# A change to a kernel

A Trainium2 kernel in Tile. Each change is traced through the code before it is run; then its result is given, and at the end why.

## The inputs

From the reference program:

~~~python
D_MODEL = 2048
BATCH = 1
SEQ = 512
DEPTH = 1
GRID_W = 64
N_MIXERS = 2
N_NA_LAYERS = (DEPTH + N_MIXERS - 1) // N_MIXERS
N_MLA_LAYERS = DEPTH // N_MIXERS
RMS_EPS = 1e-6
NA_HEADS = 16
NA_HEAD_DIM = 128
NA_WIDTH = NA_HEADS * NA_HEAD_DIM
NA_KH_MAX = 8
NA_KW = 16
MLA_HEADS = 16
Q_LORA_RANK = 512
KV_LORA_RANK = 512
QK_NOPE_DIM = 128
QK_ROPE_DIM = 64
QK_HEAD_DIM = QK_NOPE_DIM + QK_ROPE_DIM
V_HEAD_DIM = 128
MLA_WIDTH = MLA_HEADS * V_HEAD_DIM
MLA_IN_DIM = Q_LORA_RANK + KV_LORA_RANK + QK_ROPE_DIM + MLA_WIDTH
ROPE_THETA = 10000.0
Q_BLOCK = 128
kernel_name = "hybrid_na_mla_sandwich_encoder"
_drawn_inputs = setup_inputs
def setup_inputs(seed: int = 0) -> dict:
    key = jax.random.key(seed)
    ks = jax.random.split(key, 13)
    def w(k, shape, fan_in):
        return jax.random.normal(k, shape, jnp.float32) * fan_in ** -0.5
    def gain(k, shape):
        return 1.0 + 0.05 * jax.random.normal(k, shape, jnp.float32)
    return {
        "x": jax.random.normal(ks[0], (BATCH, SEQ, D_MODEL), jnp.float32),
        "norm_pre": gain(ks[1], (DEPTH, D_MODEL)),
        "norm_post": gain(ks[2], (DEPTH, D_MODEL)),
        "na_w_in": w(ks[3], (N_NA_LAYERS, D_MODEL, 4 * NA_WIDTH), D_MODEL),
        "na_rpb": 0.1 * jax.random.normal(ks[4], (N_NA_LAYERS, NA_HEADS, 2 * NA_KH_MAX - 1, 2 * NA_KW - 1), jnp.float32),
        "na_w_out": w(ks[5], (N_NA_LAYERS, NA_WIDTH, D_MODEL), NA_WIDTH),
        "mla_w_in": w(ks[6], (N_MLA_LAYERS, D_MODEL, MLA_IN_DIM), D_MODEL),
        "mla_q_norm": gain(ks[7], (N_MLA_LAYERS, Q_LORA_RANK)),
        "mla_w_q_b": w(ks[8], (N_MLA_LAYERS, Q_LORA_RANK, MLA_HEADS * QK_HEAD_DIM), Q_LORA_RANK),
        "mla_kv_norm": gain(ks[9], (N_MLA_LAYERS, KV_LORA_RANK)),
        "mla_w_kv_b": w(ks[10], (N_MLA_LAYERS, KV_LORA_RANK, MLA_HEADS * (QK_NOPE_DIM + V_HEAD_DIM)), KV_LORA_RANK),
        "mla_w_out": w(ks[11], (N_MLA_LAYERS, MLA_WIDTH, D_MODEL), MLA_WIDTH),
    }
def setup_inputs(seed=0):
    import zlib
    import numpy as np
    out = dict(_drawn_inputs(seed))
    spreads = {}
    factors = {}
    for name, (base, spread) in spreads.items():
        noise = np.random.default_rng([zlib.crc32(name.encode()), seed]).standard_normal(out[name].shape)
        drawn = base * np.exp(spread * noise) if base else spread * noise
        out[name] = jnp.asarray(drawn.astype(out[name].dtype))
    for name, factor in factors.items():
        out[name] = (out[name] * factor).astype(out[name].dtype)
    return out
~~~

## The kernel

This version passes the check below. Lines that stand in the diff are not repeated here, as marked.

~~~python
from contextlib import ExitStack
import numpy as np
import concourse.bass as bass
import concourse.tile as tile
from concourse import mybir
from concourse._compat import with_exitstack
from concourse.masks import make_identity
F32 = mybir.dt.float32
F32R = mybir.dt.float32r
AF = mybir.ActivationFunctionType
ALU = mybir.AluOpType
P = 128
D = 2048
L = 512
GRID_W = 64
ROWS = L // GRID_W
HEADS = 16
HD = 128
KW = 16
KT = D // P
# ... lines 21 to 189 stand in the diff
                scalar=-3.0e38,
# ... lines 191 to 217 stand in the diff
            (2, 1, 0, o[:, P : 3 * P]),
            (1, 0, 1, o[:, 0 : 2 * P]),
# ... lines 220 to 226 stand in the diff
                if j == 0:
# ... lines 228 to 393 stand in the diff
            lo = min(max(col - KW // 2, 0), GRID_W - KW)
# ... lines 395 to 402 stand in the diff
    x2 = np.asarray(x).reshape(L, D)
# ... lines 404 to 415 stand in the diff
        "x": x2,
# ... lines 417 to 423 stand in the diff
    feeds = {k: np.ascontiguousarray(v) for k, v in feeds.items()}
    nc = bacc.Bacc("TRN2", target_bir_lowering=False, num_devices=1)
    aps = {k: nc.dram_tensor(f"in_{k}", v.shape, mybir.dt.from_np(v.dtype), kind="ExternalInput").ap() for k, v in feeds.items()}
    out = nc.dram_tensor("out", (L, D), F32, kind="ExternalOutput").ap()
    with tile.TileContext(nc) as tc:
        na_block(tc, *(aps[k] for k in ("xT", "x", "gpre", "gpost", "w_in", "w_out", "rpb", "mask")), out)
    r = run_bass_kernel_spmd(nc, [{f"in_{k}": v for k, v in feeds.items()}], core_ids=[0])
    return r.results[0]["out"].reshape(1, L, D)
~~~

## The check

Each version is built for the chip and then run in the instruction-level simulator with its race detector on. The run must end, and the outputs must be finite and agree with the reference within bounds. A version can fail by a data race, a semaphore race, a deadlock, NaN or inf, wrong values, a read of memory that it has not written, or a refusal by the build. The simulator fills memory that was never written with NaN and refuses most reads of bytes that still belong to an earlier tile. Tile gives a tile its slot at its first write; tiles of one tag take their slots in the order in which the code first writes them, while other ready work may be reordered; a deadlock over slots is found when the kernel is built.

## Change 1, to the kernel above

~~~diff
--- before.py
+++ after.py
@@ -21,169 +21,328 @@
 EPS = 1e-6
 SCALE = HD ** -0.5
 NEG = -1.0e30
-CK = 2
 TBL = 48
-NBIG = 26
 WARM = 8
 SHIFT = P // 2
-STEPS = (
-    (("q", 0), ("k", 0), ("z", 0), ("q", 1)),
-    None,
-    (("k", 1), ("z", 1), ("q", 2), ("k", 2)),
-    (("z", 2), ("q", 3), ("k", 3), ("z", 3)),
-)
+NSTEP = HEADS // 2
+NPASS = 7
+KH = KT // 2
+SLOTS = NPASS * KH
+A11, S1, A12, N2, A22, N4, N3 = range(NPASS)
+B11, B12, B21, B22 = range(4)
+NRAW = 4
+AHEAD = 2
 @with_exitstack
 def na_block(ctx: ExitStack, tc: tile.TileContext, xT, x, gpre, gpost, w_in, w_out, rpb, mask, out):
     nc = tc.nc
     PSUM = bass.MemoryType.PSUM
     cp = ctx.enter_context(tc.tile_pool(name="cp", bufs=1))
     wp = ctx.enter_context(tc.tile_pool(name="wp", bufs=3))
-    hp = ctx.enter_context(tc.tile_pool(name="hp", bufs=KT))
-    ap = ctx.enter_context(tc.tile_pool(name="ap", bufs=2))
-    sp = ctx.enter_context(tc.tile_pool(name="sp", bufs=2))
+    ag = ctx.enter_context(tc.tile_pool(name="ag", bufs=1))
+    ap = ctx.enter_context(tc.tile_pool(name="ap", bufs=4))
+    sp = ctx.enter_context(tc.tile_pool(name="sp", bufs=1))
     pm = ctx.enter_context(tc.tile_pool(name="pm", bufs=1, space=PSUM))
-    px = ctx.enter_context(tc.tile_pool(name="px", bufs=1, space=PSUM))
-    def big(name, dt=F32):
-        return ap.tile([P, L], dt, tag="big", name=name, bufs=NBIG)
+    px = ctx.enter_context(tc.tile_pool(name="px", bufs=2, space=PSUM))
+    dp = ctx.enter_context(tc.tile_pool(name="dp", bufs=1, space=bass.MemoryType.DRAM))
+    def small(tag, name, dt=F32):
+        return ap.tile([P, L], dt, tag=tag, name=name)
+    def pair(name):
+        return ap.tile([P, 2, L], F32, tag="c", name=name, bufs=6)
+    halves = {}
+    def pair_half(i):
+        if i % 2 == 0:
+            halves[i] = pair(f"yg{i}")
+        return halves[i - i % 2][:, i % 2, :]
     gcol = cp.tile([P, KT], F32, name="gcol")
     nc.scalar.dma_start(gcol, gpre)
     nc.scalar.preload_act_table_set("exp_and_others")
-    ones = cp.tile([P, P], F32, name="ones")
-    nc.vector.memset(ones, 1.0)
+    ident = cp.tile([P, P], F32, name="ident")
+    make_identity(nc, ident)
     warm = px.tile([P, P], F32, tag="T", name="warm")
     for i in range(WARM):
-        nc.tensor.matmul(warm, ones, ones, start=True, stop=True)
-    def load_bias(h):
-        raw = sp.tile([P, 7 * TBL + 32], F32, tag="braw", name=f"braw{h}", bufs=1)
-        src = bass.AP(rpb.tensor, rpb.offset + h * 15 * TBL, [[1, 16], [TBL, 8], [1, 7 * TBL + 32]])
-        nc.sync.dma_start(raw, src)
-        bm = sp.tile([P, 3, 256], F32, tag="bm", name=f"bm{h}")
-        rev = bass.AP(raw.tensor, raw.offset + 7 * TBL + 31, [raw.ap[0], [-1, 32], [-TBL, 8]])
-        for i in range(3):
-            nc.vector.tensor_tensor(
-                bm[:, i, :].rearrange("p (a b) -> p a b", b=8),
-                rev,
-                mask_sb[:, i, :].rearrange("p (a b) -> p a b", b=8),
-                ALU.add,
-            )
-        return bm
-    def load_w(src, n, name):
-        raw = wp.tile([P, CK, L], F32, tag="raw", name=f"raw_{name}")
-        nc.sync.dma_start(raw[:, :n, :], src)
-        return raw
-    def split_w(raw, n, name):
-        hi = wp.tile([P, CK, L], F32R, tag="hi", name=f"hi_{name}")
-        lo = wp.tile([P, CK, L], F32R, tag="lo", name=f"lo_{name}")
-        nc.scalar.copy(hi[:, :n, :], raw[:, :n, :])
-        nc.vector.tensor_tensor(lo[:, :n, :], raw[:, :n, :], hi[:, :n, :].bitcast(F32), ALU.subtract)
-        return hi, lo
-    def split(src, name, alloc=None):
-        alloc = alloc or (lambda nm: big(nm, F32R))
-        hi, lo = alloc(f"{name}h"), alloc(f"{name}l")
+        nc.tensor.matmul(warm, ident, ident, start=True, stop=True)
+    mhalf = cp.tile([P, 4], F32, name="mhalf")
+    nc.gpsimd.memset(mhalf, -0.5)
+    mask_sb = cp.tile([P, 3, 32], F32, name="mask_sb")
+    edge = {}
+    for i, zero in ((0, slice(0, 64)), (3, slice(192, 256))):
+        edge[i] = cp.tile([P, 256], F32, name=f"edge{i}")
+        nc.gpsimd.memset(edge[i][:, zero], 0.0)
+    rc = cp.tile([P, 4], F32, name="rc")
+    part = cp.tile([P, 4, 4], F32, name="part")
+    ms = cp.tile([P, 4], F32, name="ms")
+    A = {(k, o): ag.tile([P, 2, 256], F32R, tag=f"a{k}_{o}", name=f"a{k}_{o}") for k in range(KH) for o in range(NPASS)}
+    T = [cp.tile([P, L], F32, name=f"t{k}") for k in range(KH)]
+    def load_t(step, q, k):
+        nc.sync.dma_start(T[k], w_in[step, q, k])
+    def add_t(step, q, k):
+        nc.gpsimd.dma_start(T[k], w_in[step, q, k], accum_op=ALU.add)
+    X = {}
+    def load_x(k, half):
+        kk, late = k % KH, k >= KH
+        if k not in X:
+            if late:
+                X[k] = small("v" if kk < 4 else "z", f"x{k}")
+            elif kk < 4:
+                X[k] = small("qk", f"x{k}")
+            else:
+                if kk % 2 == 0:
+                    X["c", kk] = pair(f"x{k}")
+                X[k] = X["c", kk - kk % 2][:, kk % 2, :]
+        hs = slice(256 * half, 256 * half + 256)
+        nc.sync.dma_start(X[k][:, hs], xT[k][:, hs])
+    def scale_x(k, half):
+        t = X[k][:, 256 * half : 256 * half + 256]
+        nc.scalar.activation(t, t, AF.Copy, scale=gcol[:, k : k + 1])
+        return t
+    def split_a(src, k, o):
+        hi, lo = A[k, o][:, 0, :], A[k, o][:, 1, :]
         nc.scalar.copy(hi, src)
         nc.vector.tensor_tensor(lo, src, hi.bitcast(F32), ALU.subtract)
+    def prep_a(o, k):
+        x0, x1 = (X.get(k), X.get(k + KH))
+        h0, h1 = slice(0, 256), slice(256, 512)
+        if o == A11:
+            split_a(scale_x(k, 0), k, o)
+        elif o == S1:
+            a, b = scale_x(k, 1), scale_x(k + KH, 1)
+            s = sp.tile([P, 256], F32, tag=f"p{1 + k % 2}", name=f"s1_{k}")
+            nc.vector.tensor_tensor(s, a, b, ALU.subtract)
+            split_a(s, k, o)
+        elif o == A12:
+            split_a(scale_x(k + KH, 0), k, o)
+            nc.vector.tensor_tensor(x0[:, h1], x0[:, h0], x0[:, h1], ALU.subtract)
+        elif o == N2:
+            nc.vector.tensor_tensor(x0[:, h0], x1[:, h1], x0[:, h1], ALU.add)
+            split_a(x0[:, h0], k, o)
+        elif o == A22:
+            split_a(x1[:, h1], k, o)
+        elif o == N4:
+            nc.vector.tensor_tensor(x0[:, h0], x1[:, h0], x0[:, h0], ALU.subtract)
+            split_a(x0[:, h0], k, o)
+        else:
+            split_a(x0[:, h1], k, o)
+    x_v = x.rearrange("(r c) d -> c r d", c=GRID_W)
+    out_v = out.rearrange("(r c) d -> c r d", c=GRID_W)
+    def square_x(i):
+        j, n = divmod(i, 4)
+        ns = slice(n * L, (n + 1) * L)
+        t = sp.tile([P, L], F32, tag=("bm", "braw")[i % 2], name=f"sq{i}")
+        if j == 0:
+            nc.sync.dma_start(t[0:64, :], x_v[56:64, :, ns])
+            nc.sync.dma_start(t[64:128, :], x_v[0:8, :, ns])
+        else:
+            nc.sync.dma_start(t, x_v[16 * j - 8 : 16 * j + 8, :, ns])
+        return lambda: nc.scalar.activation(t, t, AF.Square, accum_out=part[:, j, n : n + 1])
+    def rstd():
+        nc.vector.reduce_sum(ms, part, axis=mybir.AxisListType.X)
+        nc.vector.tensor_scalar(ms, ms, 1.0 / D, EPS, ALU.mult, ALU.add)
+        nc.gpsimd.tensor_tensor(rc, ms, mhalf, ALU.pow)
+    NIN = NSTEP * SLOTS
+    NOUT = 4 * KT
+    N = NIN + NOUT
+    def where(m):
+        return m // SLOTS, m % SLOTS // KH, m % KH
+    def is_raw(m):
+        return m >= NIN or where(m)[1] in (2, 5)
+    raws, at_prep = {}, {}
+    seq = [m for m in range(N) if is_raw(m)]
+    for i, m in enumerate(seq):
+        e = max(m - 6, seq[i - NRAW] if i >= NRAW else 0)
+        at_prep.setdefault(e, []).append(m)
+    def load_raw(m):
+        raws[m] = wp.tile([P, L], F32, tag="raw", name=f"raw{m}", bufs=NRAW)
+        if m < NIN:
+            step, p, k = where(m)
+            src = w_in[step, B21 if p == 2 else B22, k]
+        else:
+            n, k = divmod(m - NIN, KT)
+            src = w_out[n, k]
+        nc.sync.dma_start(raws[m], src)
+    W = {}
+    def prep(m):
+        if m < NIN:
+            step, p, k = where(m)
+            if step == 0:
+                prep_a(p, k)
+        src = raws.pop(m) if is_raw(m) else T[k]
+        hi = wp.tile([P, L], F32R, tag="hi", name=f"hi{m}")
+        lo = wp.tile([P, L], F32R, tag="lo", name=f"lo{m}")
+        nc.scalar.copy(hi, src)
+        nc.vector.tensor_tensor(lo, src, hi.bitcast(F32), ALU.subtract)
+        W[m] = (hi, lo)
+        if m < NIN:
+            if p == 0:
+                add_t(step, B12, k)
+            elif p == 1:
+                add_t(step, B22, k)
+            elif p == 3:
+                add_t(step, B21, k)
+            elif p == 4:
+                load_t(step, B12, k)
+                add_t(step, B22, k)
+            elif p == 6 and step + 1 < NSTEP:
+                load_t(step + 1, B11, k)
+        for r in at_prep.get(m, ()):
+            load_raw(r)
+    U, C = {}, {}
+    def chain(p):
+        return "XYXYZYZ"[p]
+    def mm_in(m):
+        step, p, k = where(m)
+        c = chain(p)
+        if p in (0, 1, 4) and k == 0:
+            b = (step + (c == "Y")) % 2
+            U[c] = [pm.tile([P, L], F32, tag=f"u{2 * b + s}", name=f"u{step}{c}{s}") for s in range(2)]
+        hi, lo = W.pop(m)
+        a = A[k, p]
+        ops = [(a[:, i, s * P : (s + 1) * P], w, s) for i, w in ((0, hi), (1, hi), (0, lo)) for s in range(2)]
+        if k == KH - 1:
+            ops.sort(key=lambda op: op[2])
+        seen = set()
+        for n, (l, r, s) in enumerate(ops):
+            nc.tensor.matmul(
+                U[c][s],
+                l,
+                r,
+                start=p in (0, 1, 4) and k == 0 and s not in seen,
+                stop=k == KH - 1 and n in (2, 5),
+                skip_group_check=True,
+            )
+            seen.add(s)
+        if k == KH - 1:
+            combine(step, p)
+    def combine(step, p):
+        u = U[chain(p)]
+        c = C.setdefault(step, {})
+        if p == 0:
+            c["12"] = pair(f"s1_{step}")
+            for s in range(2):
+                nc.scalar.copy(c["12"][:, s, :], u[s])
+        elif p == 1:
+            c["21"] = pair(f"s5_{step}")
+            for s in range(2):
+                nc.scalar.copy(c["21"][:, s, :], u[s])
+        elif p == 2:
+            c["11"] = pair(f"c11_{step}")
+            for s in range(2):
+                if step:
+                    nc.scalar.activation(c["11"][:, s, :], u[s], AF.Copy, scale=rc[:, s : s + 1])
+                else:
+                    nc.scalar.copy(c["11"][:, s, :], u[s])
+        elif p == 3:
+            c["22"] = pair(f"e_{step}")
+            for s in range(2):
+                nc.vector.tensor_tensor(c["22"][:, s, :], u[s], c["12"][:, s, :], ALU.subtract)
+            nc.vector.tensor_tensor(c["21"], c["22"], c["21"], ALU.subtract)
+        elif p == 4:
+            for s in range(2):
+                nc.vector.tensor_tensor(c["22"][:, s, :], u[s], c["22"][:, s, :], ALU.add)
+        elif p == 5:
+            for s in range(2):
+                nc.vector.tensor_tensor(c["12"][:, s, :], u[s], c["12"][:, s, :], ALU.subtract)
+            for s in range(2):
+                if step == 0:
+                    scale_c(c["11"], s, 0)
+                scale_c(c["12"], s, 0)
+        else:
+            for s in range(2):
+                nc.vector.tensor_tensor(c["21"][:, s, :], u[s], c["21"][:, s, :], ALU.subtract)
+                nc.vector.tensor_tensor(c["22"][:, s, :], c["22"][:, s, :], u[s], ALU.subtract)
+            for s in range(2):
+                scale_c(c["21"], s, 2)
+            for s in range(2):
+                scale_c(c["22"], s, 2)
+    def scale_c(t, s, j):
+        nc.scalar.activation(t[:, s, :], t[:, s, :], AF.Copy, scale=rc[:, j + s : j + s + 1])
+    T_of, q_of, k_of, z_of, v_of, bm_of, s_of, p_of, pt_of, col_of, g_of = ({} for _ in range(11))
+    graw = dp.tile([HEADS, P, L], F32, name="graw")
+    def split_v(pr, half):
+        src = C[pr][("12", "22")[half]][:, :, 0:256]
+        hi = ap.tile([P, 2, 256], F32R, tag="v", name=f"vh{pr}_{half}")
+        lo = ap.tile([P, 2, 256], F32R, tag="v", name=f"vl{pr}_{half}")
+        nc.scalar.copy(hi, src)
+        nc.vector.tensor_tensor(lo, src, hi.bitcast(F32), ALU.subtract)
+        v_of[pr, half] = (hi, lo)
+    def turn(h, kind):
+        pr, b = divmod(h, 2)
+        cols, at = (("12", "22"), 256 + b * P) if kind == "z" else (("11", "21"), 2 * b * P + (kind == "k") * P)
+        t = px.tile([P, L], F32, tag="T", name=f"t{kind}{h}")
+        for j in range(4):
+            src = C[pr][cols[j // 2]][:, j % 2, at : at + P]
+            if j:
+                dst = t[:, j * P - SHIFT : (j + 1) * P - SHIFT]
+            else:
+                dst = bass.AP(t.tensor, t.offset + L - SHIFT, [t.ap[0], [SHIFT - L, 2], [1, SHIFT]])
+            nc.tensor.transpose(dst, src, ident)
+        T_of[h, kind] = t
+    def split_q(h):
+        t = T_of.pop((h, "q"))
+        hi, lo = small("qk", f"q{h}h", F32R), small("qk", f"q{h}l", F32R)
+        nc.scalar.activation(hi, t, AF.Copy, scale=SCALE)
+        nc.vector.scalar_tensor_tensor(lo, t, SCALE, hi.bitcast(F32), ALU.mult, ALU.subtract)
+        q_of[h] = (hi, lo)
+    def split(t, name):
+        hi, lo = small("qk", f"{name}h", F32R), small("qk", f"{name}l", F32R)
+        nc.scalar.copy(hi, t)
+        nc.vector.tensor_tensor(lo, t, hi.bitcast(F32), ALU.subtract)
         return hi, lo
-    def mm3(o, a, b, start, stop):
-        ah, al = a
-        bh, bl = b
-        nc.tensor.matmul(o, ah, bh, start=start, stop=False)
-        nc.tensor.matmul(o, ah, bl, start=False, stop=False)
-        nc.tensor.matmul(o, al, bh, start=False, stop=stop)
-    xr, hT = {}, {}
-    def load_x(k, eng):
-        xr[k] = big(f"xr{k}")
-        eng.dma_start(xr[k], xT[k])
-    def take_x(k):
-        hi = hp.tile([P, L], F32R, tag="hi", name=f"hth{k}")
-        lo = hp.tile([P, L], F32R, tag="lo", name=f"htl{k}")
-        nc.scalar.activation(hi, xr[k], AF.Copy, scale=gcol[:, k : k + 1])
-        nc.vector.scalar_tensor_tensor(
-            lo, xr[k], gcol[:, k : k + 1], hi.bitcast(F32), ALU.mult, ALU.subtract
+    def split_k(h):
+        k_of[h] = split(T_of.pop((h, "k")), f"k{h}")
+    def gate0(h):
+        t = T_of[h, "z"]
+        a, m = small("z", f"za{h}"), small("z", f"zm{h}")
+        nc.scalar.activation(a, t, AF.Abs)
+        nc.scalar.activation(m, t, AF.Relu, scale=-1.0)
+        z_of[h] = (a, m)
+    def gate1(h):
+        a, m = z_of[h]
+        nc.scalar.activation(a, a, AF.Tanh, scale=0.5)
+        nc.scalar.activation(m, m, AF.Exp, scale=-1.0)
+    def gate2(h):
+        a, m = z_of[h]
+        nc.vector.scalar_tensor_tensor(a, a, 1.0, m, ALU.add, ALU.mult)
+        nc.vector.tensor_tensor(m, T_of.pop((h, "z")), a, ALU.mult)
+        z_of[h] = m
+    def load_bias(h):
+        raw = sp.tile([P, L], F32, tag="braw", name=f"braw{h}")
+        src = bass.AP(rpb.tensor, rpb.offset + h * 15 * TBL, [[1, 16], [TBL, 8], [1, 7 * TBL + 32]])
+        nc.sync.dma_start(raw[:, 0 : 7 * TBL + 32], src)
+        bm_of[h] = (raw, sp.tile([P, 3, 256], F32, tag="bm", name=f"bm{h}"))
+    def bias(h, i):
+        raw, bm = bm_of[h]
+        rev = bass.AP(raw.tensor, raw.offset + 7 * TBL + 31, [raw.ap[0], [-1, 32], [-TBL, 8]])
+        nc.vector.tensor_tensor(
+            bm[:, i, :].rearrange("p (a b) -> p a b", b=8),
+            rev,
+            mask_sb[:, i, :].unsqueeze(2).to_broadcast([P, 32, 8]),
+            ALU.add,
         )
-        hT[k] = (hi, lo)
-    def square_x(k):
-        nc.scalar.activation(xr[k], xr[k], AF.Square)
-        if k:
-            nc.gpsimd.tensor_tensor(xr[0], xr[0], xr[k], ALU.add)
-    rstd_b = cp.tile([P, L], F32, name="rstd_b")
-    rc = cp.tile([P, 4], F32, name="rc")
-    def rstd_columns():
-        acc = xr[0]
-        pc = px.tile([P, 4], F32, tag="T", name="pc")
-        for t in range(4):
-            nc.tensor.matmul(pc[:, t : t + 1], acc[:, t * P : (t + 1) * P], ones[:, 0:1], start=True, stop=True)
-        ms = cp.tile([P, 4], F32, name="ms")
-        nc.vector.tensor_scalar(ms, pc, 1.0 / D, EPS, ALU.mult, ALU.add)
-        nc.gpsimd.tensor_tensor(rc, ms, mhalf, ALU.pow)
-    def rstd_rows():
-        dg = big("dg")
-        for t in range(4):
-            nc.vector.tensor_scalar(dg[:, t * P : (t + 1) * P], ident, rc[:, t : t + 1], None, ALU.mult)
-        pb = px.tile([P, L], F32, tag="O", name="pb")
-        nc.tensor.matmul(pb, ones, dg, start=True, stop=True)
-        nc.scalar.copy(rstd_b, pb)
-    q_of, k_of, z_of, bm_of, s_of, p_of, pt_of, g_of = ({} for _ in range(8))
-    v_of = {}
-    def evac(kind, ps, h):
-        t = big(f"{kind}{h}")
-        for dst, src in ((slice(0, L - SHIFT), slice(SHIFT, L)), (slice(L - SHIFT, L), slice(0, SHIFT))):
-            if kind == "q":
-                nc.vector.scalar_tensor_tensor(t[:, dst], ps[:, src], SCALE, rstd_b[:, src], ALU.mult, ALU.mult)
-            else:
-                nc.vector.tensor_tensor(t[:, dst], ps[:, src], rstd_b[:, src], ALU.mult)
-        if kind == "q":
-            q_of[h] = split(t, f"q{h}")
-        elif kind == "k":
-            k_of[h] = split(t, f"k{h}")
-        else:
-            z_of[h] = t
-    def evac_v(ps, j, grp):
-        hi, lo = big(f"v{grp}_{j}h", F32R), big(f"v{grp}_{j}l", F32R)
-        s = rc[:, j : j + 1]
-        nc.scalar.activation(hi, ps, AF.Copy, scale=s)
-        nc.vector.scalar_tensor_tensor(lo, ps, s, hi.bitcast(F32), ALU.mult, ALU.subtract)
-        v_of[grp, j] = (hi, lo)
-    def gate(h):
-        z = z_of[h]
-        e = big(f"e{h}")
-        nc.scalar.activation(e, z, AF.Exp, scale=-1.0)
-        nc.vector.tensor_scalar(e, e, 1.0, None, ALU.add)
-        nc.vector.reciprocal(e, e)
-        nc.vector.tensor_tensor(z, z, e, ALU.mult)
     WIN = {0: (0, 64), 1: (64, 256), 2: (192, 0), 3: (256, 192)}
     VALID = {0: (64, 256), 1: (0, 256), 2: (0, 256), 3: (0, 192)}
-    def scores(h):
+    def scores(h, a):
         qh, ql = q_of[h]
         kh, kl = k_of[h]
-        for a, order in ((0, (0, 1)), (1, (3, 2))):
-            s = px.tile([P, L], F32, tag="S", name=f"s{h}_{a}", bufs=2)
-            for i in order:
-                tok, col = WIN[i]
-                mm3(
-                    s[:, col : col + 256],
-                    (qh[:, i * P : (i + 1) * P], ql[:, i * P : (i + 1) * P]),
-                    (kh[:, tok : tok + 256], kl[:, tok : tok + 256]),
-                    True,
-                    True,
+        s = px.tile([P, L], F32, tag="S", name=f"s{h}_{a}")
+        for i in ((0, 1), (3, 2))[a]:
+            tok, col = WIN[i]
+            for n, (l, r) in enumerate(((qh, kh), (qh, kl), (ql, kh))):
+                nc.tensor.matmul(
+                    s[:, col : col + 256], l[:, i * P : (i + 1) * P], r[:, tok : tok + 256], start=n == 0, stop=n == 2
                 )
-            s_of[h, a] = s
-    def softmax(h):
-        bm = bm_of[h]
-        mx = sp.tile([P, 4], F32, tag="mx", name=f"mx{h}")
-        sm = sp.tile([P, 4], F32, tag="sm", name=f"sm{h}")
-        nm = sp.tile([P, 4], F32, tag="nm", name=f"nm{h}")
-        rs = sp.tile([P, 4], F32, tag="rs", name=f"rs{h}")
-        for i in (0, 1, 3, 2):
+        s_of[h, a] = s
+    def add_bias(h, a):
+        if a == 0:
+            col_of[h] = [sp.tile([P, 4], F32, tag=t, name=f"{t}{h}") for t in ("mx", "sm", "nm", "rs")]
+        mx, _, nm, _ = col_of[h]
+        for i in ((0, 1), (3, 2))[a]:
             lo, hi = VALID[i]
             base = 256 * (i % 2)
-            if i in (0, 3):
-                p = edge[i]
-            else:
-                p = sp.tile([P, 256], F32, tag=f"p{i}", name=f"p{h}_{i}")
+            p = edge[i] if i in (0, 3) else sp.tile([P, 256], F32, tag=f"p{i}", name=f"p{h}_{i}")
             nc.vector.tensor_tensor_reduce(
                 out=p[:, lo:hi],
-                in0=s_of[h, i // 2][:, base + lo : base + hi],
-                in1=bm[:, (0, 1, 1, 2)[i], lo:hi],
+                in0=s_of[h, a][:, base + lo : base + hi],
+                in1=bm_of[h][1][:, (0, 1, 1, 2)[i], lo:hi],
                 op0=ALU.add,
                 op1=ALU.max,
                 scale=1.0,
@@ -191,27 +350,33 @@
                 accum_out=mx[:, i : i + 1],
             )
             p_of[h, i] = p
-        nc.vector.tensor_scalar(nm, mx, -1.0, None, ALU.mult)
-        for i in (0, 1, 3, 2):
+        c = slice(2 * a, 2 * a + 2)
+        nc.vector.tensor_scalar(nm[:, c], mx[:, c], -1.0, None, ALU.mult)
+    def exps(h, a):
+        _, sm, nm, rs = col_of[h]
+        for i in ((0, 1), (3, 2))[a]:
             lo, hi = VALID[i]
-            p = p_of[h, i]
-            nc.scalar.activation(
-                p[:, lo:hi], p[:, lo:hi], AF.Exp, bias=nm[:, i : i + 1], accum_out=sm[:, i : i + 1]
-            )
-        nc.vector.reciprocal(rs, sm)
-        for i in (0, 1, 3, 2):
+            p = p_of[h, i][:, lo:hi]
+            nc.scalar.activation(p, p, AF.Exp, bias=nm[:, i : i + 1], accum_out=sm[:, i : i + 1])
+        c = slice(2 * a, 2 * a + 2)
+        nc.vector.reciprocal(rs[:, c], sm[:, c])
+    def norm(h, a):
+        rs = col_of[h][3]
+        for i in ((0, 1), (3, 2))[a]:
             lo, hi = VALID[i]
-            p = p_of[h, i]
-            nc.vector.tensor_scalar(p[:, lo:hi], p[:, lo:hi], rs[:, i : i + 1], None, ALU.mult)
-    def p_tiles(h, a):
+            p = p_of[h, i][:, lo:hi]
+            nc.scalar.activation(p, p, AF.Copy, scale=rs[:, i : i + 1])
+    def turn_p(h, a):
         src = (((0, 0), (3, 1), (0, 1), (1, 0)), ((1, 1), (2, 0), (2, 1), (3, 0)))[a]
-        pt = px.tile([P, L], F32, tag="T", name=f"pt{h}_{a}")
+        t = px.tile([P, L], F32, tag="T", name=f"pt{h}_{a}")
         for j, (i, half) in enumerate(src):
-            p = p_of[h, i]
-            nc.tensor.transpose(pt[:, j * P : (j + 1) * P], p[:, half * P : (half + 1) * P], ident)
-        pt_of[h, a] = split(pt, f"pt{h}_{a}")
+            nc.tensor.transpose(t[:, j * P : (j + 1) * P], p_of[h, i][:, half * P : (half + 1) * P], ident)
+        T_of[h, a] = t
+    def split_p(h, a):
+        pt_of[h, a] = split(T_of.pop((h, a)), f"pt{h}_{a}")
     def pv(h):
-        o = px.tile([P, L], F32, tag="O", name=f"o{h}")
+        o = px.tile([P, L], F32, tag="T", name=f"o{h}")
+        pr, b = divmod(h, 2)
         first = True
         for j, a, half, dst in (
             (0, 0, 0, bass.AP(o.tensor, o.offset, [o.ap[0], [3 * P, 2], [1, P]])),
@@ -220,7 +385,7 @@
             (3, 1, 1, o[:, 2 * P : 4 * P]),
         ):
             ph, pl = pt_of[h, a]
-            vh, vl = (t[:, (h % 4) * P : (h % 4 + 1) * P] for t in v_of[h // 4, j])
+            vh, vl = (t[:, j % 2, b * P : (b + 1) * P] for t in v_of[pr, j // 2])
             m = slice(half * 256, half * 256 + 256)
             for n, (l, r) in enumerate(((vh, ph), (vh, pl), (vl, ph))):
                 rr = r[:, m]
@@ -228,166 +393,167 @@
                     rr = rr.rearrange("p (a b) -> p a b", b=P)
                 nc.tensor.matmul(dst, l, rr, start=first, stop=(j == 3 and n == 2), skip_group_check=True)
                 first = False
-        g = ap.tile([P, L], F32, tag="g", name=f"g{h}", bufs=HEADS)
-        nc.vector.tensor_tensor(g, o, z_of[h], ALU.mult)
-        g_of[h] = g
-    def attend(h):
-        return (
-            lambda: (scores(h), softmax(h)),
-            lambda: gate(h),
-            lambda: p_tiles(h, 0),
-            lambda: p_tiles(h, 1),
-            lambda: pv(h),
-        )
-    NCH = KT // CK
+        T_of[h, "o"] = o
+    def gated(h):
+        g = z_of[h]
+        nc.vector.scalar_tensor_tensor(g, T_of.pop((h, "o")), 0.5, g, ALU.mult, ALU.mult)
+        if h >= HEADS - 2:
+            g_of[h] = g
+    def keep_g(h):
+        if h < HEADS - 2:
+            nc.sync.dma_start(graw[h], z_of[h])
+    G = {}
+    def split_g(h):
+        if h in g_of:
+            g = g_of[h]
+        else:
+            g = small("z", f"gr{h}")
+            nc.sync.dma_start(g, graw[h])
+        def go():
+            k, o = h % KH, h // KH
+            hi, lo = (
+                ag.tile([P, 2, 256], F32R, tag=f"a{k}_{2 * o + i}", name=f"g{h}_{i}").rearrange("p a b -> p (a b)")
+                for i in range(2)
+            )
+            nc.scalar.copy(hi, g)
+            nc.vector.tensor_tensor(lo, g, hi.bitcast(F32), ALU.subtract)
+            G[h] = (hi, lo)
+        return go
     beside = {}
+    def at(m, f, *args):
+        beside.setdefault(m, []).append(lambda: f(*args))
+    HEAD = (
+        (0, turn, "k"),
+        (1, split_k),
+        (1, turn, "q"),
+        (2, split_q),
+        (2, turn, "z"),
+        (3, gate0),
+        (3, scores, 0),
+        (4, gate1),
+        (5, scores, 1),
+        (5, add_bias, 0),
+        (6, gate2),
+        (7, exps, 0),
+        (8, add_bias, 1),
+        (10, exps, 1),
+        (12, norm, 0),
+        (13, norm, 1),
+        (15, turn_p, 0),
+        (16, split_p, 0),
+        (17, turn_p, 1),
+        (18, split_p, 1),
+        (20, pv),
+        (21, gated),
+        (23, keep_g),
+    )
+    def when(h, c):
+        pr, b = divmod(h, 2)
+        base = (pr + 1) * SLOTS
+        return base + c + (3, 26)[b] if pr < NSTEP - 1 else base + (1, 6)[b] + c // 3
     for h in range(HEADS):
-        step = min(4 * (h // 4) + 2 + h % 4, 16)
-        at = (-4, 0, -2, -1, 1) if h == HEADS - 2 else (0, 0, 2, 3, 4)
-        for c, f in zip(at, attend(h)):
-            beside.setdefault(NCH * step + c, []).append(f)
-    for h, c in ((HEADS - 2, 2), (HEADS - 1, 5)):
-        beside.setdefault(NCH * 16 + c, []).append(lambda h=h: split_g(h))
-    def run_beside(at):
-        for f in beside.get(at, ()):
-            f()
-    load_x(0, nc.sync)
-    ident = cp.tile([P, P], F32, name="ident")
-    make_identity(nc, ident)
-    mhalf = cp.tile([P, 4], F32, name="mhalf")
-    nc.gpsimd.memset(mhalf, -0.5)
-    mask_sb = cp.tile([P, 3, 256], F32, name="mask_sb")
-    edge = {}
-    for i, zero in ((0, slice(0, 64)), (3, slice(192, 256))):
-        edge[i] = cp.tile([P, 256], F32, name=f"edge{i}")
-        nc.gpsimd.memset(edge[i][:, zero], 0.0)
-    ahead, squared = 1, 0
-    for step in range(16):
-        grp = step // 4
-        units = STEPS[step % 4]
-        h0 = 4 * grp
-        plan = [1, 1] + [CK] * ((KT - 2) // CK) if step == 0 else [CK] * (KT // CK)
-        banks = [pm.tile([P, L], F32, tag=f"u{u}", name=f"u{u}_{step}") for u in range(4)]
-        def take(u):
-            if units is None:
-                evac_v(banks[u], u, grp)
-            else:
-                evac(units[u][0], banks[u], h0 + units[u][1])
-        k0 = 0
-        for c, n in enumerate(plan):
-            raw = load_w(w_in[step, k0 : k0 + n].rearrange("k p c -> p k c"), n, f"{step}_{c}")
-            if step == 0:
-                while ahead < min(KT, 2 * (k0 + n)):
-                    load_x(ahead, nc.sync)
-                    ahead += 1
-                for k in range(k0, k0 + n):
-                    take_x(k)
-            hi, lo = split_w(raw, n, f"{step}_{c}")
-            if step == 0:
-                while squared < (KT if k0 + n == KT else k0):
-                    square_x(squared)
-                    squared += 1
-            if step == 0 and c == 4:
-                nc.sync.dma_start(mask_sb, mask)
-            if c == 5:
-                bm_of[h0 + step % 4] = load_bias(h0 + step % 4)
-            if step == 0 and c == 0:
-                for a, b in ((hi, 0), (hi, 1), (lo, 0)):
-                    for u in range(4):
-                        nc.tensor.matmul(
-                            banks[u], a[:, 0, u * P : (u + 1) * P], hT[0][b], start=a is hi and b == 0, stop=False
-                        )
-                k0 += n
-                continue
-            for u in range(4):
-                cs = slice(u * P, (u + 1) * P)
-                for j in range(n):
-                    k = k0 + j
-                    if units is None:
-                        w = (hi[:, j, :], lo[:, j, :])
-                        mm3(banks[u], tuple(t[:, cs] for t in hT[k]), w, k == 0, k == KT - 1)
-                    else:
-                        mm3(banks[u], (hi[:, j, cs], lo[:, j, cs]), hT[k], k == 0, k == KT - 1)
-                if c == len(plan) - 1:
-                    if step:
-                        take(u)
-                    elif u == 0:
-                        rstd_columns()
-                    elif u == 2:
-                        rstd_rows()
-            k0 += n
-            run_beside(NCH * step + c)
-        if step == 0:
-            for u in range(4):
-                take(u)
-    g_split = {}
-    def split_g(h):
-        def alloc(nm):
-            return hp.tile([P, L], F32R, tag="hi" if nm.endswith("h") else "lo", name=f"s{nm}")
-        g_split[h] = split(g_of[h], f"g{h}", alloc)
-    for h in range(HEADS - 2):
-        split_g(h)
-    part = cp.tile([P, 4, 4], F32, name="part")
+        for c, f, *args in HEAD:
+            at(when(h, c), f, h, *args)
+        last = h == HEADS - 1
+        at(when(h, 0) - (2 if last else 11), load_bias, h)
+        for i in range(3):
+            at(when(h, 0) - (0 if last else 7 - i), bias, h, i)
+    for pr in range(NSTEP):
+        at((pr + 1) * SLOTS - 4, split_v, pr, 0)
+        at((pr + 1) * SLOTS + 2, split_v, pr, 1)
+    done = {}
+    def fetch_g(h):
+        done[h] = split_g(h)
+    for h in range(HEADS):
+        if h < HEADS - 2:
+            m = NIN - SLOTS + 17 + 3 * h if h < HEADS - 4 else NIN + h - HEADS + 4
+            at(m, fetch_g, h)
+            at(m + 4, lambda h=h: done.pop(h)())
+        else:
+            at(when(h, 23), lambda h=h: split_g(h)())
+    for i in range(16):
+        pending = {}
+        def begin(i=i):
+            pending[i] = square_x(i)
+        at(12 + 2 * i, begin)
+        at(16 + 2 * i, lambda i=i: pending.pop(i)())
+    at(47, rstd)
+    at(40, lambda: nc.sync.dma_start(mask_sb, mask))
     ms3 = cp.tile([P, 4], F32, name="ms3")
     msy = cp.tile([P, 4], F32, name="msy")
     rcy = cp.tile([P, 4], F32, name="rcy")
-    out_v = out.rearrange("(r c) d -> c r d", c=GRID_W)
-    x_v = x.rearrange("(r c) d -> c r d", c=GRID_W)
-    yg, xres = {}, {}
-    for n in range(4):
-        banks = [pm.tile([P, L], F32, tag=f"u{t}", name=f"y{t}_{n}") for t in range(4)]
-        ns = slice(n * L, (n + 1) * L)
-        gb = big(f"gpost{n}")
-        nc.gpsimd.dma_start(gb, gpost[ns].partition_broadcast(P))
-        ws = {}
-        def mm_out(t, c):
-            ts = slice(t * P, (t + 1) * P)
-            hi, lo = ws[c]
-            for j in range(CK):
-                k = c * CK + j
-                gh, gl = g_split[k]
-                mm3(banks[t], (gh[:, ts], gl[:, ts]), (hi[:, j, :], lo[:, j, :]), k == 0, k == KT - 1)
-        tail = 3 if n == 3 else 0
-        for c in range(NCH):
-            src = w_out[c * CK * P : (c + 1) * CK * P, ns].rearrange("(k p) c -> p k c", p=P)
-            ws[c] = split_w(load_w(src, CK, f"o{n}_{c}"), CK, f"o{n}_{c}")
-            if c < NCH - tail:
+    yg, xres, gb, Y = {}, {}, {}, {}
+    def spare(i, name):
+        return ag.tile([P, L], F32, tag=f"a{i % KH}_{A22 + i // KH}", name=name)
+    def mm_out(m, ts):
+        n, k = divmod(m - NIN, KT)
+        if k == 0:
+            Y[n] = [pm.tile([P, L], F32, tag=f"u{t}", name=f"y{n}_{t}") for t in range(4)]
+        hi, lo = W[m]
+        gh, gl = G[k]
+        for t in ts:
+            tsl = slice(t * P, (t + 1) * P)
+            for i, (l, r) in enumerate(((gh, hi), (gl, hi), (gh, lo))):
+                nc.tensor.matmul(Y[n][t], l[:, tsl], r, start=k == 0 and i == 0, stop=k == KT - 1 and i == 2)
+    def finish(n, t):
+        col = slice(t, t + 1)
+        bank = Y[n][t]
+        y = yg[n, t] = spare(16 + n * 4 + t, f"yg{n}_{t}") if n < 2 else pair_half(n * 4 + t)
+        nc.scalar.activation(y, bank, AF.Square, accum_out=part[:, t, n : n + 1])
+        if n == 2:
+            nc.vector.reduce_sum(ms3[:, col], part[:, t, 0:3], axis=mybir.AxisListType.X)
+            nc.vector.tensor_scalar(ms3[:, col], ms3[:, col], 1.0 / D, EPS, ALU.mult, ALU.add)
+        if n == 3:
+            nc.vector.tensor_scalar(msy[:, col], part[:, t, 3:4], 1.0 / D, ms3[:, col], ALU.mult, ALU.add)
+            nc.gpsimd.tensor_tensor(rcy[:, col], msy[:, col], mhalf[:, 0:1], ALU.pow)
+        nc.vector.tensor_tensor(y, bank, gb[n], ALU.mult)
+        if n == 3:
+            for q in range(4):
+                r = xres[t, q]
+                if q == 1:
+                    nc.scalar.activation(yg[q, t], yg[q, t], AF.Copy, scale=rcy[:, col])
+                    nc.gpsimd.tensor_tensor(r, yg[q, t], r, ALU.add)
+                else:
+                    nc.vector.scalar_tensor_tensor(r, yg[q, t], rcy[:, col], r, ALU.mult, ALU.add)
+                eng = nc.scalar if t == 3 and q % 2 else nc.sync
+                eng.dma_start(out_v[16 * t : 16 * t + 16, :, q * L : (q + 1) * L], r)
+    def load_res(t, q):
+        xres[t, q] = spare(4 * t + q, f"xres{t}_{q}")
+        nc.sync.dma_start(xres[t, q], x_v[16 * t : 16 * t + 16, :, q * L : (q + 1) * L])
+    for k in range(KH):
+        load_x(k, 0)
+        load_t(0, B11, k)
+    for m in range(-AHEAD, N):
+        if m + AHEAD < N:
+            prep(m + AHEAD)
+        if 0 <= m < KH:
+            load_x(m, 1)
+            load_x(m + KH, 1)
+        elif KH <= m < 2 * KH:
+            load_x(m, 0)
+        if m < 0:
+            continue
+        if m < NIN:
+            mm_in(m)
+        else:
+            n, k = divmod(m - NIN, KT)
+            if k == 4:
+                gb[n] = T[n]
+                nc.sync.dma_start(gb[n], gpost[n * L : (n + 1) * L].partition_broadcast(P))
+            if n == 2 and k % 4 == 3:
+                for q in range(4):
+                    load_res(k // 4, q)
+            if k < KT - 2:
+                mm_out(m, range(4))
+            elif k == KT - 1:
                 for t in range(4):
-                    mm_out(t, c)
-            if n == 0:
-                run_beside(NCH * 16 + c)
-            if n == 2 and c % 2 == 1:
-                t = c // 2
-                for m in range(4):
-                    xres[t, m] = big(f"xres{t}_{m}")
-                    nc.sync.dma_start(xres[t, m], x_v[16 * t : 16 * t + 16, :, m * L : (m + 1) * L])
-        for t in range(4):
-            for c in range(NCH - tail, NCH):
-                mm_out(t, c)
-            col = slice(t, t + 1)
-            sq = big(f"ysq{n}_{t}")
-            nc.scalar.activation(sq, banks[t], AF.Square, accum_out=part[:, t, n : n + 1])
-            if n == 2:
-                nc.vector.reduce_sum(ms3[:, col], part[:, t, 0:3], axis=mybir.AxisListType.X)
-                nc.vector.tensor_scalar(ms3[:, col], ms3[:, col], 1.0 / D, EPS, ALU.mult, ALU.add)
-            if n == 3:
-                nc.vector.tensor_scalar(msy[:, col], part[:, t, 3:4], 1.0 / D, ms3[:, col], ALU.mult, ALU.add)
-                nc.gpsimd.tensor_tensor(rcy[:, col], msy[:, col], mhalf[:, 0:1], ALU.pow)
-            y = ap.tile([P, L], F32, tag="g", name=f"yg{n}_{t}", bufs=HEADS)
-            nc.vector.tensor_tensor(y, banks[t], gb, ALU.mult)
-            yg[n, t] = y
-            if n == 3:
-                for m in range(4):
-                    r = xres[t, m]
-                    if m == 1:
-                        nc.scalar.activation(yg[m, t], yg[m, t], AF.Copy, scale=rcy[:, col])
-                        nc.gpsimd.tensor_tensor(r, yg[m, t], r, ALU.add)
-                    else:
-                        nc.vector.scalar_tensor_tensor(r, yg[m, t], rcy[:, col], r, ALU.mult, ALU.add)
-                    eng = nc.scalar if t == 3 and m % 2 else nc.sync
-                    eng.dma_start(out_v[16 * t : 16 * t + 16, :, m * L : (m + 1) * L], r)
+                    mm_out(m - 1, [t])
+                    mm_out(m, [t])
+                    finish(n, t)
+        for f in beside.get(m, ()):
+            f()
 def _mask():
-    m = np.full((P, 3, GRID_W // 2, ROWS), NEG, np.float32)
+    m = np.full((P, 3, GRID_W // 2), NEG, np.float32)
     for typ, i in ((0, 0), (1, 1), (2, 3)):
         for c in range(16):
             col = 16 * i + c
@@ -395,8 +561,8 @@
             for kc in range(32):
                 key = 16 * i - 8 + kc
                 if lo <= key < lo + KW and 0 <= key < GRID_W:
-                    m[c * ROWS : (c + 1) * ROWS, typ, kc, :] = 0.0
-    return np.ascontiguousarray(m.reshape(P, 3, 256))
+                    m[c * ROWS : (c + 1) * ROWS, typ, kc] = 0.0
+    return m
 def kernel(x, norm_pre, norm_post, na_w_in, na_rpb, na_w_out, **unused):
     import concourse.bacc as bacc
     from concourse.bass_utils import run_bass_kernel_spmd
@@ -404,12 +570,14 @@
     xT = x2.reshape(ROWS, GRID_W, KT, P).transpose(2, 3, 1, 0).reshape(KT, P, L)
     xT = np.roll(xT, SHIFT, axis=2)
     gpre = np.asarray(norm_pre)[0].reshape(KT, P).T
-    w5 = np.asarray(na_w_in)[0].reshape(KT, P, 4, HEADS, HD)
-    w_in = []
-    for step in range(16):
-        units = STEPS[step % 4] or [("v", j) for j in range(4)]
-        w_in.append(np.concatenate([w5[:, :, "qkvz".index(a), 4 * (step // 4) + j] for a, j in units], axis=-1))
-    w_in = np.stack(w_in)
+    w5 = np.asarray(na_w_in)[0].reshape(2, KH, P, 4, NSTEP, 2, HD)
+    w_in = np.empty((NSTEP, 2, 2, KH, P, L), np.float32)
+    for half in range(2):
+        for side, units in enumerate((((0, 0), (1, 0), (0, 1), (1, 1)), ((2, 0), (2, 1), (3, 0), (3, 1)))):
+            for i, (kind, b) in enumerate(units):
+                w_in[:, half, side, :, :, i * HD : (i + 1) * HD] = w5[half, :, :, kind, :, b].transpose(2, 0, 1, 3)
+    w_in = w_in.reshape(NSTEP, 4, KH, P, L)
+    w_out = np.asarray(na_w_out)[0].reshape(KT, P, 4, L).transpose(2, 0, 1, 3)
     rpb = np.pad(np.asarray(na_rpb)[0][:, ::-1, ::-1], ((0, 0), (0, 0), (8, TBL - 39)))
     feeds = {
         "xT": xT,
@@ -417,7 +585,7 @@
         "gpre": gpre,
         "gpost": np.asarray(norm_post)[0],
         "w_in": w_in,
-        "w_out": np.asarray(na_w_out)[0],
+        "w_out": w_out,
         "rpb": rpb,
         "mask": _mask(),
     }
~~~

### Trace

1. The diff in order.
- Constants: `NPASS = 7`, `KH = 8`, so `SLOTS = 56`. `NIN = 448`, `NOUT = 64`, `AHEAD = 2`.
- Pools: `ag` (56 activation tiles), `ap` (tags `qk`, `v`, `z`, `c`), `sp` with one slot per tag, `px` with two slots for each of `T` and `S`, a DRAM pool for `graw`.
- Input phase: a seven-product block multiplication with `prep_a`, `load_t`, `add_t`, `mm_in`, `combine`.
- Statistics: `square_x` fills `part`, and `rstd` turns it into `rc`. `scale_c` reads `rc`.
- Head work: `turn`, the splits, gates, bias, softmax, `pv`, `gated`, a spill to `graw`, placed by `at`.
- Output phase: `mm_out`, `finish`, `spare`, `load_res`.
- Host: `mask` loses its last dimension, and `w_in` and `w_out` are re-laid.

2. Does it fit in SBUF? The total is near the limit, so it is summed in bytes with tiny tiles rounded to 32. `cp` is 16384 for `T`, 2048 for `edge`, 512 for `ident`, 384 for `mask_sb`, and about 320 for the rest: 19648. `wp` is 8192 + 6144 + 6144 = 20480. `ag` is 56 x 2048 = 114688. `ap` is 3 x 4 x 2048 + 6 x 4096 = 49152. `sp` is 1024 + 1024 + 3072 + 2048 + 128 = 7296. The sum is 211264, against about 212,800 usable (the Trainium skill's SBUF page gives about 208 KiB on trn2). It fits, by about 1,500 bytes. PSUM: `u0` to `u3` take four banks, and `T` and `S` two each: eight of eight.

3. Is the algebra right? `T[k]` holds B11 at p=0, then B11+B12, then B11+B12+B22 at p=3, then the sum of all four at p=4, and B12+B22 at p=6. The A sides are A11, A21-A22, A12, A22+A11-A21, A22, A12-(A22+A11-A21), A11-A21.
- Chain X: A11·B11 + A12·B21 = C11.
- Chain Y after p=5: A11(B11+B12) + A12·B22, and subtracting the saved A11·B11 leaves C12.
- E = A11·B12 + N2·B22. Chain Z less (E - S5) reduces to A21·B11 + A22·B21.
- E + A22·sum - Z reduces to A21·B12 + A22·B22.
All four blocks come out.

4. Are the activation halves loaded before use? The first read of x0's second half is `prep(8)`, called at m=6. `load_x(0, 1)` and `load_x(8, 1)` are issued at m=0. `prep(16)` at m=14 needs x8's first half, issued at m=8 by `elif KH <= m < 2 * KH`. For k=7, `prep(15)` runs at m=13, after the loads of m=7. These are in order.

5. Who writes `part`? `square_x(i)` starts at 12+2i and its activation runs at 16+2i, so i=15 ends at m=46. Tags `bm` and `braw` have one slot each: square i is traced at 16+2i, the same m as the start of i+2, and the list holds i's closure first. No slot cycle arises there.

6. Who writes `rc` before its first read? The only writer is `nc.gpsimd.tensor_tensor(rc, ms, mhalf, ALU.pow)` inside `rstd`, registered by `at(47, rstd)`. The readers are `scale_c` and the `if step:` branch of pass 2. At step 0, pass 0 (m=7), pass 1 (m=15), pass 2 (m=23, `step` is 0, plain copy), pass 3 (m=31) and pass 4 (m=39) do not touch it. Pass 5 covers m=40..47, and `combine(0, 5)` is called when `k == KH - 1`, at m=47. There it executes `scale_c(c["11"], s, 0)` and `scale_c(c["12"], s, 0)`, whose scale is `rc[:, j + s : j + s + 1]`.

7. Which comes first within m=47? The loop body runs `if m < NIN: mm_in(m)`, and only after it `for f in beside.get(m, ()): f()`. So `combine(0, 5)` is traced inside `mm_in(47)`, and `rstd` after it. Could an earlier call exist? `at(47, rstd)` is the sole registration, and `rc` has no memset. Could the dependency tracking swap them? It derives edges from code order. The read comes first, so the later pow becomes a write-after-read, which holds the write behind the read. Four activations take their scale from `rc` columns 0 and 1 with nothing in them. The columns for pass 6 at m=55 are written by then, and so is everything in step 1.

8. Slot pressure on tag `c`, six slots. At m=79 the live pairs are step 0's four and step 1's `s1` and `s5`. `c11_1` waits for head 1's turns at m=82..84. Those turns need only `T` and `C[0]`, and chain Y's matmuls do not need `c11_1`, so other ready work can go ahead. No cycle is visible.

9. Remaining places. `mask` is loaded at m=40 and first used by `bias(0, 0)` at m=52. `load_bias(0)` at m=48 follows the last square. For heads 14 and 15, bias tiles are replaced at m=454, after `add_bias(14, 1)` at m=451. Tag `v`: x8..x11 are last read in pass 5's preparation (at most m=45), and `split_v(0, 0)` comes at m=52. `turn` writes PSUM with fp32 transposes of fp32 sources and no accumulation, which is legal. `pv` opens one bank with a single `start` and uses later first writes to clear bits, as the Trainium skill's PSUM page allows for columns in one bank.

10. Weighing. The order in step 7 holds on every schedule, since the tracked dependency fixes it. The values would go into C11 and C12 of the first pair, but the read of unwritten bytes itself is met before any wrong number or NaN reaches an output. The builder might refuse a tile read before its first write gives it a slot, which is less sure. The forecast is a read of `rc` before anything has written it.

Verdict before the run: it reads memory that it has not written, or goes out of bounds (chance of passing: 5 in 100).

### Result

The version deadlocked.

~~~text
DeadlockException: Deadlock detected!
Tile tz15_7736 (needed by I-7737, InstMatmult from kernel.py::277) is waiting for a slot of tag 'T' of pool 'px' (bufs=2); all of that tag's slots are held by pt14_1_7713, tq15_7727.
Tile q15h_7732 (needed by I-7734, InstActivation from kernel.py::282) is waiting for a slot of tag 'qk' of pool 'ap' (bufs=4); all of that tag's slots are held by k15h_7723, k15l_7724, pt14_0h_7709, pt14_0l_7710.
Tile hi465_7978 (needed by I-7980, InstTensorCopy from kernel.py::171) is waiting for a slot of tag 'hi' of pool 'wp' (bufs=3); all of that tag's slots are held by hi462_7914, hi463_7949, hi464_7972.
Tile y1_0_8026 (needed by I-8030, InstMatmult from kernel.py::497) is waiting for a slot of tag 'u0' of pool 'pm' (bufs=1); all of that tag's slots are held by y0_0_7493.
Tile y1_1_8027 (needed by I-8033, InstMatmult from kernel.py::497) is waiting for a slot of tag 'u1' of pool 'pm' (bufs=1); all of that tag's slots are held by y0_1_7494.
Tile y1_2_8028 (needed by I-8036, InstMatmult from kernel.py::497) is waiting for a slot of tag 'u2' of pool 'pm' (bufs=1); all of that tag's slots are held by y0_2_7495.
Tile y1_3_8029 (needed by I-8039, InstMatmult from kernel.py::497) is waiting for a slot of tag 'u3' of pool 'pm' (bufs=1); all of that tag's slots are held by y0_3_7496.
Tile raw469_7982 (needed by I-7983, InstDMACopy from kernel.py::161) is waiting for a slot of tag 'raw' of pool 'wp' (bufs=4); all of that tag's slots are held by raw465_7886, raw466_7918, raw467_7953, raw468_7976.
If the tiles on a line above must be live at the same time, raise bufs= for their tag or give some of them another tag.
  line 596, in kernel: with tile.TileContext(nc) as tc:
~~~

## Trying a fix

In the last pair, `base + (1, 6)[b] + c // 3` puts head 14's `turn_p`/`split_p` 0 and `turn_p` 1 at m=454, head 15's `turn`, `split_k` and `split_q` at 454 too, and head 14's `split_p` 1 and `pv` at 455. Tag `qk` (bufs=4) holds `pt14_0h`, `pt14_0l`, `k15h`, `k15l`; `q15h` waits for `pv(14)`, which needs `pt14_1`'s halves, queued behind `q15`. So `pt14_1` and `tq15` keep tag `T` from `tz15`. The `hi`, `u0` to `u3` and `raw` lines follow, as G[14] and G[15] never come. Head 15 must start after `pv(14)` in code order: offset 7. Offset 8 would put `split_g(15)` at 463, after its use. Separately, steps 6 and 7 stand: `rstd` must precede `mm_in(47)`.

~~~diff
--- before.py
+++ after.py
@@ -451,5 +451,5 @@
         pr, b = divmod(h, 2)
         base = (pr + 1) * SLOTS
-        return base + c + (3, 26)[b] if pr < NSTEP - 1 else base + (1, 6)[b] + c // 3
+        return base + c + (3, 26)[b] if pr < NSTEP - 1 else base + (1, 7)[b] + c // 3
     for h in range(HEADS):
         for c, f, *args in HEAD:
@@ -478,5 +478,5 @@
         at(12 + 2 * i, begin)
         at(16 + 2 * i, lambda i=i: pending.pop(i)())
-    at(47, rstd)
+    at(46, rstd)
     at(40, lambda: nc.sync.dma_start(mask_sb, mask))
     ms3 = cp.tile([P, 4], F32, name="ms3")
~~~

At m=455 head 14's entries run first, so `pt14_1` and `pv(14)` precede `k15` and `q15`; `o14` and one more tile fill tag `T`, and `gated(14)` needs no new slot. `split_g(15)` moves to 462, one step before its use at 463, with no margin left. At m=46 the last square is listed before `rstd`, so `rc` is written before its readers. The simulation has not yet run, so a numerical or race fault may remain. Chance of passing: 77 in 100.

The patched version passed the check.

The run confirms that both edits together pass the check; neither was tested alone, and the patched version was not run on a chip. The patch cures the fault. It gives up one step of overlap between heads 14 and 15. That head 15 "must start after `pv(14)`" is stricter than the messages need: by code order it is enough that `split_p(14, 1)` stands before `split_k(15)` and `pv(14)` before `turn(15, "q")`, which is untested. Offsets `(0, 6)` would also put `pv(14)` ahead of head 15's first turn, untested; a fifth `qk` slot of 2048 bytes would exceed step 2's spare of about 1,500.

## Why change 1 failed

The deciding rule is the check's statement that tiles of one tag are first written in code order: a later head's tile that can get its slot only when the earlier head frees one may not stand before a tile that the earlier head still needs in order to free it. Before the change, the query, key and probability splits shared tag `big`, with `NBIG = 26` slots, and `rstd_columns()` ran ahead of every use of `rc`.

On a chip. The build stops while the instructions are being ordered, so no program exists and nothing reaches a chip.

The trace in hindsight. Step 10's forecast was wrong. Step 8 names no cycle on tag `c`, and the messages report none there, but it tested only that tag, at steps 0 and 1. No step worked out `(1, 6)[b] + c // 3` for heads 14 and 15 over `qk` and `T`. Step 9 visited those heads for bias tiles only, and there placed their replacement at m=454; `load_bias(15)` first writes `braw` at 452, which does no harm. Listing the functions at 454 and 455 beside the slot counts would have shown the order.

Steps 6 and 7 read the code order rightly, and the patched version has `at(46, rstd)`. What the early read would have given was not run, since the build stopped first. Step 10 ranked it first although the slots at the last pair had not been checked, and a deadlock over slots is found when the kernel is built.

To carry over. When a schedule overlaps the stages of two heads that share tags, list the first writes of each shared tag in code order at the seam between the heads. Check that no later head's tile that must wait for one of the earlier head's slots stands before a tile that the instruction releasing that slot still needs.
